# A change to a kernel

A Trainium2 kernel in raw Bass. Each change is traced through the code before it is run; then its result is given, and at the end why.

## The inputs

From the reference program:

~~~python
D_MODEL = 1024
BATCH = 1
SEQ = 512
DEPTH = 2
MEM_LEN = 256
N_EVEN = (DEPTH + 1) // 2
N_ODD = DEPTH // 2
MIX_WIDTH = D_MODEL
EPS = 1e-6
Q_BLOCK = 128
HGRN_DIM = 128
HGRN_WIDTH = MIX_WIDTH // 2
HGRN_HEADS = HGRN_WIDTH // HGRN_DIM
HGRN_CHUNK = 64
DIFF_WIDTH = MIX_WIDTH - HGRN_WIDTH
DIFF_HEADS = 4
DIFF_V_DIM = DIFF_WIDTH // DIFF_HEADS
DIFF_QK_DIM = DIFF_V_DIM // 2
FOX_WIDTH = MIX_WIDTH // 2
FOX_HEADS = 8
FOX_DIM = FOX_WIDTH // FOX_HEADS
CONV_CH = MIX_WIDTH - FOX_WIDTH
CONV_WIDTH = 31
XATTN_HEADS = 4
XATTN_DIM = D_MODEL // XATTN_HEADS
D_FF = 2816
EVEN_IN = 4 * HGRN_WIDTH + 3 * DIFF_WIDTH
EVEN_SPLITS = [HGRN_WIDTH, 2 * HGRN_WIDTH, 3 * HGRN_WIDTH, 4 * HGRN_WIDTH,
               4 * HGRN_WIDTH + DIFF_WIDTH, 4 * HGRN_WIDTH + 2 * DIFF_WIDTH]
ODD_IN = 3 * FOX_WIDTH + FOX_HEADS + 2 * CONV_CH
ODD_SPLITS = [FOX_WIDTH, 2 * FOX_WIDTH, 3 * FOX_WIDTH, 3 * FOX_WIDTH + FOX_HEADS,
              3 * FOX_WIDTH + FOX_HEADS + CONV_CH]
~~~

The reference program's inputs, by name, type and shape:

~~~text
x: float32 [1, 512, 1024]
mem: float32 [1, 256, 1024]
ffn_norm_pre: float32 [2, 2, 1024]
ffn_norm_post: float32 [2, 2, 1024]
ffn_w_gate: float32 [2, 2, 1024, 2816]
ffn_w_up: float32 [2, 2, 1024, 2816]
ffn_w_down: float32 [2, 2, 2816, 1024]
mix_norm_pre: float32 [2, 1024]
mix_norm_post: float32 [2, 1024]
even_w_in: float32 [1, 1024, 3584]
even_w_out: float32 [1, 1024, 1024]
hgrn_lb_logits: float32 [1, 512]
hgrn_norm_g: float32 [1, 512]
diff_lambda: float32 [1, 4, 64]
diff_norm_g: float32 [1, 512]
odd_w_in: float32 [1, 1024, 2568]
odd_w_out: float32 [1, 1024, 1024]
fox_f_bias: float32 [1, 8]
conv_w: float32 [1, 31, 512]
conv_b: float32 [1, 512]
conv_ln_g: float32 [1, 512]
conv_ln_b: float32 [1, 512]
xattn_norm_pre: float32 [2, 1024]
xattn_norm_post: float32 [2, 1024]
mem_norm_g: float32 [2, 1024]
xattn_w_q: float32 [2, 1024, 1024]
xattn_w_kv: float32 [2, 1024, 2048]
xattn_w_o: float32 [2, 1024, 1024]
~~~

## The kernel

This version passes the check below. Parts that the changes do not touch are left out, as marked.

~~~python
import math
from collections import Counter
import numpy as np
import concourse.bass as bass
from concourse import mybir
D = 1024
SEQ = 512
MEM = 256
FF = 2816
DEPTH = 2
assert (DEPTH + 1) // 2 == 1
P = 128
KT = D // P
# ... lines 14 to 17 left out
GC = 512
PK = 2
RAW_SLOTS = 4
SPLIT_SLOTS = 4
# ... lines 22 to 28 left out
QUADS = 3
# ... lines 30 to 33 left out
WOVEN_UNITS = ("B11", "T1", "T2", "B21", "T3", "B22", "T4")
WOVEN_SUMS = ("T1", "T2", "T3", "T4")
WOVEN_CORNERS = ("B11", "B12", "B22", "B21")
WOVEN_BY_DMA = ("B11", "B21", "B22")
# ... lines 38 to 52 left out
def stages():
    out = []
    def ffn(l, j):
        for n, (_, ng) in enumerate(FF_GROUPS):
            out.append(("gate_up", l, (j, n), ng, KT // PK))
            if n < len(FF_GROUPS) - 1:
                out.append(("quads", l, (j, n), 1, len(quad_pieces())))
            else:
                out.append(("down", l, (j, n), 2, ng))
    for l in range(DEPTH):
        ffn(l, 0)
        out.append(("even_in", l, None, 7, 4) if l % 2 == 0 else ("odd_in", l, None, 6, 4))
        late = l % 2
        out.append(("kv", l, None, KV_GROUPS - late, 2))
        out.append(("mix_out", l, "late_kv" if late else None, 2, 4))
        out.append(("xq", l, None, 2, 4))
        out.append(("xo", l, None, 2, 4))
        ffn(l, 1)
    return out
EVEN_COLS = [("a_f", 512), ("a_q", 0), ("a_g", 1536), ("a_i", 1024), ("b_q", 2048), ("b_k", 2560), ("b_v", 3072)]
ODD_COLS = [("d_g", 2056), ("c_f", 1536), ("d_a", 1544), ("c_q", 0), ("c_k", 512), ("c_v", 1024)]
TOKEN_MAJOR = ("a_i", "b_v", "c_v")
LEVELS = [64, 32, 16, 8, 4, 2, 1]
# ... lines 76 to 82 stand in the diff
    LAM_INIT = 0.8 - 0.6 * math.exp(-0.3 * 0)
    FLOAT = 4
    top = [(int(nc.sbuf_base) + 511) // 512 * 512]
    def place(name, shape, dt=f32, at=None, size=FLOAT):
        n = (int(np.prod(shape[1:])) * size + 31) // 32 * 32
        if at is None:
            at = top[0]
            top[0] += n
        assert at + n <= nc.sbuf_usable_end, (name, at + n - nc.sbuf_usable_end)
        return nc.alloc_sbuf_tensor_at(name, shape, dt, offset=at)
# ... lines 93 to 97 left out
    h = place("h", [P, TT, D])
    s_hi = place("s_hi", [P, 4, 4, HALF], f32r, h_at)
    y_at = top[0]
    y = place("y", [P, KT, SEQ])
    y_rows = place("y_rows", [P, TT, D], f32, y_at)
    corner_sums = place("corner_sums", [P, 4, 4, HALF], f32, y_at)
    x_at = top[0]
    xhi = place("xhi", [P, KT, SEQ], f32r)
    xlo = place("xlo", [P, KT, SEQ], f32r)
    raw = place("raw", [P, RAW_SLOTS, PK, GC])
    whi = place("whi", [P, SPLIT_SLOTS, PK, GC], f32r)
# ... lines 109 to 114 stand in the diff
    h_scratch = place("h_scratch", [P, D], f32, ring_at + D * FLOAT)
    rsb_at = top[0]
    rsb = place("rsb", [P, SEQ])
    c22 = place("c22", [P, 2, HALF], f32, rsb_at)
    ident = place("ident", [P, P])
# ... lines 120 to 200 left out
    pT_hi = [place(f"pT_hi{n}", [P, 2, 2 * MT, HALF], f32r, at(c)) for n, c in enumerate((NB, 10240))]
    pT_lo = [place(f"pT_lo{n}", [P, 2, 2 * MT, HALF], f32r, at(c)) for n, c in enumerate((3 * NB, 12288))]
    xv_hi = [place(f"xv_hi{n}", [P, MT, D], f32r, at(c)) for n, c in enumerate((7 * NB + 1024, 0))]
    xv_lo = [place(f"xv_lo{n}", [P, MT, D], f32r, at(c)) for n, c in enumerate((4 * NB, UN))]
    xq_hi = place("xq_hi", [P, TT, SEQ], f32r, y_at)
    xk_hi = place("xk_hi", [P, TT, MEM], f32r, y_at + NB * FLOAT)
    xq_lo = [place(f"xq_lo{n}", [P, TT, SEQ], f32r, at(c)) for n, c in enumerate((5 * NB, UN + NB))]
    xk_lo = [place(f"xk_lo{n}", [P, TT, MEM], f32r, at(c)) for n, c in enumerate((2 * NB, UN + 5 * NB + 3072))]
    PS = nc.alloc_psum_tensor("ps", [P, 8, 512], f32)
    flat = lambda t: t.rearrange("p a b -> p (a b)")
# ... lines 211 to 213 left out
    blocks_of = lambda b0, b1: PS[:, b0:b1, :].rearrange("p a (b j) -> p (a b) j", j=P)
    def sem(name):
        return nc.alloc_semaphore(name)
    x_loaded = [sem("first_half_loaded"), sem("second_half_loaded")]
    mem_loaded, rows_loaded, rest_loaded, small_loaded, stored = map(sem, (
# ... lines 219 to 225 stand in the diff
    bank_free = [sem("even_banks_free"), sem("odd_banks_free")]
    vector_step, scalar_step, pool_step = map(sem, ("vector_step", "scalar_step", "pool_step"))
    consts_ready, tables_ready, vec_ready, rest_ready, mem_squared, mem_scaled, memT_ready, lam_exp = map(sem, (
        "consts_ready", "tables_ready", "vec_ready", "rest_ready", "mem_squared", "mem_scaled", "memT_ready", "lam_exp"))
    transposed, x_transposed, post_gain_loaded, post_gain_used = map(sem, (
        "transposed", "x_transposed", "post_gain_loaded", "post_gain_used"))
    h_ready, xhi_ready, xlo_ready, m_hi_ready, m_lo_ready = map(sem, (
        "h_ready", "xhi_ready", "xlo_ready", "m_hi_ready", "m_lo_ready"))
    h_squared, ring_squared, ring_summed = map(sem, ("h_squared", "ring_squared", "ring_summed"))
    var_ready, rstd_ready, rstd_in_split, mean_ready, spread_ready, spread_used = map(sem, (
        "var_ready", "rstd_ready", "rstd_in_split", "mean_ready", "spread_ready", "spread_used"))
    pre_gain_loaded, rows_gained = sem("pre_gain_loaded"), sem("rows_gained")
    gate_scaled, up_scaled, gate_silu, product_ready, sums_ready, mid_hi_ready, mid_lo_ready = map(sem, (
        "gate_scaled", "up_scaled", "gate_silu", "product_ready", "sums_ready", "mid_hi_ready", "mid_lo_ready"))
    w11_loaded, w12_loaded, w21_loaded, combined, product_done, product_read, product_copied = map(sem, (
        "w11_loaded", "w12_loaded", "w21_loaded", "combined", "product_done", "product_read", "product_copied"))
    tile_done, y_ready, y_squared, proj_ready, v_ready, y_mixed = map(sem, (
        "tile_done", "y_ready", "y_squared", "proj_ready", "v_ready", "y_mixed"))
    scores_ready, negmax_ready, exp_done, probs_ready = map(sem, (
        "scores_ready", "negmax_ready", "exp_done", "probs_ready"))
    probsT_ready, probsT_copied, o_ready, o_copied = map(sem, (
        "probsT_ready", "probsT_copied", "o_ready", "o_copied"))
    head_scaled, kv_copied, recip_ready = sem("head_scaled"), sem("kv_copied"), sem("recip_ready")
    half_read = sem("half_read")
    squares_added = sem("squares_added")
    pT_hi_ready, pT_lo_ready, xv_hi_ready, xv_lo_ready = map(sem, (
        "pT_hi_ready", "pT_lo_ready", "xv_hi_ready", "xv_lo_ready"))
    xk_hi_ready, xk_lo_ready, xq_hi_ready, xq_lo_ready = map(sem, (
        "xk_hi_ready", "xk_lo_ready", "xq_hi_ready", "xq_lo_ready"))
    softplus_ready, level_diff, level_exp, level_ready, level_scores, level_merged = map(sem, (
        "softplus_ready", "level_diff", "level_exp", "level_ready", "level_scores", "level_merged"))
    decay_ready, cross_ready, cross_scores, cross_copied, cum_ready, cum_hi_ready, cum_lo_ready = map(sem, (
        "decay_ready", "cross_ready", "cross_scores", "cross_copied", "cum_ready", "cum_hi_ready", "cum_lo_ready"))
    sigmoid_ready, conv_ready, conv_added, conv_summed, conv_centred, conv_scaled = map(sem, (
        "sigmoid_ready", "conv_ready", "conv_added", "conv_summed", "conv_centred", "conv_scaled"))
    y_silu, cv_scaled = sem("y_silu"), sem("cv_scaled")
    input_var_ready, input_rstd_ready, rows_scaled = map(sem, ("input_var_ready", "input_rstd_ready", "rows_scaled"))
    STAGES = stages()
    R21, R22, R11, R12 = range(4)
# ... lines 265 to 270 stand in the diff
    SCALED_AT = [n + 2 for n in SPREAD_AT]
    HI_AT = [n + 1 for n in SCALED_AT[:4]]
    ADDED = 4
    TOKENS = [slice(0, HALF), slice(HALF, SEQ)]
# ... lines 275 to 286 left out
    def group_pieces(kind, g, n, arg=None, l=0):
# ... lines 288 to 290 left out
        return sum(group_pieces(kind, g, n, arg, l) for g in range(ng))
# ... lines 292 to 296 left out
    def gain_of(kind, l, arg):
        return {"even_in": MIX_PRE, "odd_in": MIX_PRE, "xq": X_PRE}[kind] + l * KT if kind != "gate_up" else \
            FFN_PRE + (2 * l + arg[0]) * KT
    def ends_sublayer(kind, arg):
        return kind in ("mix_out", "xo", "down")
    def post_gain_rows(kind, l, arg):
        if kind == "down":
            return A["ffn_norm_post"][l, arg[0]:arg[0] + 1]
        return A["mix_norm_post" if kind == "mix_out" else "xattn_norm_post"][l:l + 1]
# ... lines 306 to 309 left out
    def opens(n_stage):
        return n_stage + 1 < len(STAGES)
    def tile(t):
        return slice(t * P, (t + 1) * P)
# ... lines 314 to 349 stand in the diff
        eng.wait_ge(raw_full[n % RAW_SLOTS], 32 * (n // RAW_SLOTS + 1))
    pass_of = {base: k for k, (base, _, _) in enumerate(passes)}
    units_at = {base + i: (k, units) for k, (base, _, _) in enumerate(passes) for i, units in enumerate(quad_pieces())}
    READS = ["P1", "P2", "P5", "P6", "P3a", "P3b", "P7a", "P7b", "P4a", "P4b"]
# ... lines 354 to 357 left out
    def product_out(k, name):
        pairs = sum(opening(i) for i in range(k))
        if opening(k) and name in COPIES:
            return product_copied, len(COPIES) * pairs + 1 + COPIES.index(name)
        own = [n for n in READS if not (opening(k) and n in COPIES)]
        return product_read, len(READS) * k - len(COPIES) * pairs + 1 + own.index(name)
# ... lines 364 to 383 left out
    for kind, l, arg, ng, n in STAGES:
# ... lines 385 to 394 left out
    class Engine:
# ... lines 396 to 399 left out
        def run(self, ins, s=None, n=1):
            s = self.chain if s is None else s
            self.made[s.name] += n
            ins.then_inc(s, n)
            self.last = (s, self.made[s.name])
        def own(self):
            self.eng.wait_ge(*self.last)
        def await_(self, s, n=1):
            self.seen[s.name] += n
            self.eng.wait_ge(s, self.seen[s.name])
        def release_banks(self):
            self.eng.wait_ge(*self.last).then_inc(bank_free[self.group % 2], 1)
        def group_done(self):
            self.eng.wait_ge(pieces_used, self.piece + SPLIT_SLOTS)
# ... lines 414 to 420 left out
    def _(sp):
        def load_x(half):
            sp.dma_start(h[:, 2 * half:2 * half + 2, :],
                         A["x"][0][half * HALF:(half + 1) * HALF].rearrange("(t p) d -> p t d", p=P)).then_inc(x_loaded[half], 16)
        def load_rest():
            r = 0
            for name in ("mem_norm_g", "hgrn_norm_g", "diff_norm_g", "conv_b", "conv_ln_g", "conv_ln_b"):
                src = A[name].rearrange("l (k p) -> (l k) p", p=P)
                sp.dma_start(rows[r:r + src.shape[0], 1, :], src).then_inc(rest_loaded, 16)
                r += src.shape[0]
            sp.dma_start(rows[0:CONV_W * CONV_T, 2, :],
                         A["conv_w"][0].rearrange("w (c p) -> (w c) p", p=P)).then_inc(rest_loaded, 16)
            sp.dma_start(mem_in[:], A["mem"][0].rearrange("(t p) d -> p t d", p=P)).then_inc(mem_loaded, 16)
            sp.dma_start(lam_in[:], A["diff_lambda"].broadcast_to([P, 4, 64])).then_inc(small_loaded, 16)
            with nc.allow_non_contiguous_dma("eight biases, one to a partition"):
                sp.dma_start(fbias[:, 0:1], A["fox_f_bias"].rearrange("o h -> h o")).then_inc(small_loaded, 16)
# ... lines 437 to 444 stand in the diff
            base, _, q0 = passes[k]
            w = A["ffn_w_down"][l, j]
            if k == 0:
                sp.wait_ge(memT_ready, 1)
            else:
                await_lo(sp, passes[k - 1][0] + len(quad_pieces()) - 1)
                if q0 == 0:
                    sp.wait_ge(pieces_used, base - 4 * FF_GROUPS[0][1] + 1 + SPLIT_SLOTS)
            for n in corners:
                t, loaded, odd, c0 = ((w11, w11_loaded, 1, 0), (w12, w12_loaded, 1, GC), (w21, w21_loaded, 0, 0))[n]
                for q in range(QUADS):
                    k0 = (2 * (q0 + q) + odd) * P
                    sp.dma_start(t[:, q, :], w[k0:k0 + P, c0:c0 + GC]).then_inc(loaded, 16)
        def last_corner(w, k0, n):
            def halves(slot):
                for i in range(n):
                    yield raw[:, slot, i, :], w[k0 + 2 * i * P:k0 + (2 * i + 1) * P, GC:D]
# ... lines 462 to 477 left out
        def four_rows(w, k0, c0):
            def halves(slot):
                dst = raw[:, slot].rearrange("p a (b n) -> p (a b) n", n=256)
# ... lines 481 to 484 left out
        def forget_rows(w, c0):
            def halves(slot):
                dst = raw[:, slot].rearrange("p a (b n) -> p (a b) n", n=P)
# ... lines 488 to 490 left out
            return halves
        def keep_h():
            kept[0] += 1
            sp.wait_ge(rows_scaled, TT * kept[0])
# ... lines 495 to 505 stand in the diff
            first_piece = piece
            if kind == "gate_up":
                j, n = arg
                g0 = FF_GROUPS[n][0]
                after = piece + stage_pieces(kind, l, arg, ng, np_)
                for g in range(ng):
                    for kp in range(4):
# ... lines 513 to 516 left out
                        if loads == RAW_SLOTS:
                            load_rest()
                        if woven(kind, l, arg, g):
                            w = A["ffn_w_gate" if WOVEN_CORNERS[kp][2] == "1" else "ffn_w_up"][l, j]
# ... lines 521 to 564 left out
            if ends_sublayer(kind, arg):
                sp.wait_ge(pieces_used, first_piece + 1 + SPLIT_SLOTS)
                if ended:
                    sp.wait_ge(post_gain_used, ended)
                if kind == "down" and scaled_rows("gate_up", l, arg):
                    restore_h()
                sp.dma_start(post_gain[:], post_gain_rows(kind, l, arg).broadcast_to([P, D])).then_inc(post_gain_loaded, 16)
                ended += 1
                if opens_scaled(n_stage):
                    _, l_next, (j_next, _), _, _ = STAGES[n_stage + 1]
                    sp.dma_start(pre_gain[:], A["ffn_norm_pre"][l_next, j_next:j_next + 1].broadcast_to([P, D])).then_inc(pre_gain_loaded, 16)
        assert piece == total_pieces
        parts = [(t, 0, D) for t in range(TT - 1)] + [(TT - 1, 0, D // 2), (TT - 1, D // 2, D)]
        for n, (t, c0, c1) in enumerate(parts):
            sp.wait_ge(h_ready, TT * (ended - 1) + n + 1)
            sp.dma_start(out[0, t * P:(t + 1) * P, c0:c1], h[:, t, c0:c1]).then_inc(stored, 16)
        sp.wait_ge(stored, 16 * len(parts))
    @block.gpsimd
    def _(pool):
# ... lines 584 to 591 left out
        E.run(g.memset(neg_half[:], -0.5))
        on_diagonal(ident[:], [[-1, P]])
        E.own()
        pool.wait_ge(*E.last).then_inc(consts_ready, 1)
        def power(n, c0=0, to=rstd, of=var):
# ... lines 597 to 604 stand in the diff
        def make_tables():
            on_diagonal(head_sel_f[:], [[-1, FOX_HEADS], [0, P]])
            on_diagonal(ident_bf[:], [[-1, P]])
            E.run(g.iota(position[:], pattern=[[1, SEQ]], base=0, channel_multiplier=0,
                         allow_small_or_imprecise_dtypes=True))
# ... lines 610 to 618 left out
            for n, L in enumerate(LEVELS):
# ... lines 620 to 632 left out
        for n_stage, (kind, l, arg, ng, np_) in enumerate(STAGES):
# ... lines 634 to 673 left out
    def _(act):
        E = Engine(act, scalar_step)
        a = nc.scalar.activation
        def split(n):
            slot = n % SPLIT_SLOTS
            if raw_of[n] is None:
                split_units(n, slot)
                return
            from_slot = raw_of[n] % RAW_SLOTS
            if n in sum_at:
                act.wait_ge(corners_summed, sum_at[n][0])
# ... lines 685 to 692 stand in the diff
                return
            hi, full = piece_rows(whi, slot, len(gains)), piece_rows(raw, from_slot, len(gains))
# ... lines 695 to 700 stand in the diff
            for i, (name, q) in enumerate(units):
                if name == "B11":
                    act.wait_ge(w11_loaded, loaded_corners(k))
                elif name == "B21":
                    act.wait_ge(w21_loaded, loaded_corners(k))
                elif name == "B22":
                    at_raw = first_raw + q // 2
                    act.wait_ge(raw_full[at_raw % RAW_SLOTS], 32 * (at_raw // RAW_SLOTS + 1))
                else:
                    act.wait_ge(combined, sum_made(k, name, q))
                if i == 0:
                    act.wait_ge(pieces_used, n + 1)
                last = a(whi[:, slot, i, :], unit_source(k, name, q), ACT.Copy)
            last.then_inc(hi_made, 1)
# ... lines 715 to 734 left out
        def square_tile(kind, bank, t, done):
            if t == TT - 1:
                act.wait_ge(pieces_used, done)
# ... lines 738 to 740 left out
        def close_sublayer(kind, n, n_stage):
# ... lines 742 to 744 left out
            if kind != "down":
                act.wait_ge(pieces_used, done)
# ... lines 747 to 753 left out
            def next_h(t):
                E.await_(h_ready)
                act.wait_ge(h_squared, E.made[h_squared.name])
# ... lines 757 to 811 left out
        def input_hi(k, ready=None):
            if ready is not None:
                E.await_(ready)
            E.run(a(xhi[:, k, :], y[:, k, :], ACT.Copy), xhi_ready)
        softplus_last = [None]
        def softplus_step(n):
# ... lines 818 to 821 left out
            elif n == 1:
                E.run(a(soft[:], soft[:], ACT.Exp, scale=-1.0))
            elif n == 2:
                E.run(a(soft[:], soft[:], ACT.Ln, bias=ones[:, 0:1]), softplus_ready)
# ... lines 826 to 831 stand in the diff
        def exponents_of(nk_of, probs):
            t0 = E.seen[probsT_ready.name]
            def exponents(i):
                E.await_(negmax_ready)
                if i >= 2:
# ... lines 837 to 852 left out
        def attention(n_steps, n_blocks, o_copy, exponents, probsT, meanwhile=None, kv_layer=None, started=False,
# ... lines 854 to 856 left out
            for i in range(n_steps + 2):
# ... lines 858 to 873 left out
                if kv_layer is not None and i - 1 in kv_at and kv_at.index(i - 1) % 2 == 1:
                    n = kv_at.index(i - 1)
                    act.wait_ge(pieces_used, base + n + 1 + SPLIT_SLOTS)
# ... lines 877 to 916 left out
        def plain_high(g, mids):
            act.wait_ge(product_ready, mids)
            a(plain_hi[:, 2 * g:2 * g + 2, :], paired(mid[:, 4:8, :]), ACT.Copy).then_inc(mid_hi_ready, 2)
        def block_high(g, mids):
            act.wait_ge(product_ready, mids)
            a(mid_hi[:, g, 4:7, :], mid[:, 4:7, :], ACT.Copy).then_inc(mid_hi_ready, 1)
        def sums_of_blocks_high(g, sums):
            act.wait_ge(sums_ready, sums)
            a(mid_hi[:, g, 0:4, :], mid[:, 0:4, :], ACT.Copy).then_inc(mid_hi_ready, 1)
# ... lines 926 to 935 left out
        def weave(w, group, mids, held_mid):
# ... lines 937 to 939 left out
            def keep(unit, dst, src):
                act.wait_ge(pieces_used, base + unit + 1 + SPLIT_SLOTS)
                a(dst, src, ACT.Copy).then_inc(product_kept, 1)
# ... lines 943 to 965 left out
            act.wait_ge(pieces_used, base + len(WOVEN_UNITS) + SPLIT_SLOTS)
            a(c21, x_out, ACT.Silu).then_inc(gate_silu, 1)
        mids = sums = 0
        for n_stage, (kind, l, arg, ng, np_) in enumerate(STAGES):
# ... lines 970 to 1016 left out
            if kind == "quads":
                k = pass_of[base_piece - 2]
                def copy(name):
                    if opening(k):
                        src, dst, done = product_at(k, name, E.group)
                        if done is None:
                            act.wait_ge(pieces_used, passes[k][0] + len(quad_pieces()) + SPLIT_SLOTS)
# ... lines 1024 to 1166 left out
            if kind == "odd_in":
# ... lines 1168 to 1186 left out
                act.wait_ge(pieces_used, E.piece + 1 + SPLIT_SLOTS)
# ... lines 1188 to 1208 left out
    def _(dve):
        E = Engine(dve, vector_step)
        v = nc.vector
        def split(n):
            slot = n % SPLIT_SLOTS
            if raw_of[n] is None:
                dve.wait_ge(hi_made, n + 1)
# ... lines 1216 to 1220 left out
            from_slot = raw_of[n] % RAW_SLOTS
# ... lines 1222 to 1224 left out
            if gains is None:
                dve.wait_ge(hi_made, n + 1)
                v.tensor_tensor(flat(wlo[:, slot]), flat(raw[:, from_slot]), flat(whi[:, slot]).bitcast(f32),
                                SUB).then_inc(lo_made, 1)
                return
            dve.wait_ge(hi_made, n + 1)
            lo, hi, full = [piece_rows(t, at_slot, len(gains)) for t, at_slot in ((wlo, slot), (whi, slot), (raw, from_slot))]
            for k, c in enumerate(gains):
                last = v.scalar_tensor_tensor(out=lo[:, k, :], in0=full[:, k, :], scalar=vec[:, c:c + 1],
                                              in1=hi[:, k, :].bitcast(f32), op0=MUL, op1=SUB)
            last.then_inc(lo_made, 1)
        def sum_corners(n):
            if n not in sum_at:
                return
            count, name, unit, corner = sum_at[n]
            b11, b12, b22, b21 = [raw[:, corner[c] % RAW_SLOTS] for c in WOVEN_CORNERS]
            if name == "T1":
                await_raw(dve, corner["B11"])
                await_raw(dve, corner["B12"])
                ins = v.tensor_tensor(flat(b12), flat(b12), flat(b11), SUB)
            if name == "T2":
                await_raw(dve, corner["B22"])
                await_lo(dve, unit["T1"])
                ins = v.tensor_tensor(flat(b12), flat(b22), flat(b12), SUB)
            if name == "T3":
                await_lo(dve, unit["B11"])
# ... lines 1251 to 1260 stand in the diff
                split(E.piece + LOOKAHEAD)
                sum_corners(E.piece + LOOKAHEAD + 1)
            E.piece += 1
        def variance(src, n, cols):
            E.run(v.tensor_scalar(var[:, 0:cols], src, 1.0 / n, EPS, MUL, ADD), var_ready)
# ... lines 1266 to 1269 left out
        def input_lo(k, src=None):
            E.await_(xhi_ready)
            E.run(v.tensor_tensor(xlo[:, k, :], y[:, k, :] if src is None else src, xhi[:, k, :].bitcast(f32), SUB),
# ... lines 1273 to 1286 left out
        def memory_lo(l, ks=range(KT)):
# ... lines 1288 to 1293 left out
        def reads_of(k, group):
            def read(name):
                src, dst, done = product_at(k, name, group)
                if done is None:
                    dve.wait_ge(pieces_used, passes[k][0] + len(quad_pieces()) + SPLIT_SLOTS)
# ... lines 1299 to 1302 left out
                elif E.made[product_read.name]:
                    dve.wait_ge(product_read, E.made[product_read.name])
# ... lines 1305 to 1311 left out
        def t2_sums(k, q0, n):
            base, first_raw, _ = passes[k]
            at_raw = first_raw + q0 // 2
            await_lo(dve, base + piece_of(quad_units().index(("T1", q0 + n - 1))))
            dve.wait_ge(combined, len(SUMS) * k + 1)
            dve.wait_ge(raw_full[at_raw % RAW_SLOTS], 32 * (at_raw // RAW_SLOTS + 1))
            E.run(v.tensor_tensor(w12[:, q0:q0 + n, :], raw[:, at_raw % RAW_SLOTS, 0:n, :], w12[:, q0:q0 + n, :], SUB), combined)
        def t3_sums(k, q0, n):
            await_lo(dve, passes[k][0] + piece_of(quad_units().index(("B11", q0 + n - 1))))
            dve.wait_ge(combined, sum_made(k, "T2", q0))
            E.run(v.tensor_tensor(w11[:, q0:q0 + n, :], w12[:, q0:q0 + n, :], w11[:, q0:q0 + n, :], SUB), combined)
        def t4_sums(k, q0, n):
            await_lo(dve, passes[k][0] + piece_of(quad_units().index(("B21", q0 + n - 1))))
# ... lines 1325 to 1356 left out
        def close_sublayer(kind, n, n_stage):
# ... lines 1358 to 1377 left out
            def add_second(t):
                if kind != "down":
                    return
                if t == TT - 1:
                    dve.wait_ge(pieces_used, done + n)
# ... lines 1383 to 1386 left out
            def weigh(t):
                result_variance(t)
                made = gained(t, 1, second)
# ... lines 1390 to 1395 left out
            def update(t, made, parts=1):
                dve.wait_ge(*made)
# ... lines 1398 to 1404 left out
            def gain_rows(t):
                if t == 0:
                    E.await_(pre_gain_loaded, 16)
                dve.wait_ge(h_ready, E.made[h_ready.name])
                E.run(v.tensor_tensor(y_rows[:, t, :], h[:, t, :], pre_gain[:], MUL), rows_gained)
            if kind == "down":
                dve.wait_ge(pieces_used, done)
# ... lines 1412 to 1428 left out
            if not opens(n_stage):
                update(0, take(0))
                update(1, take(1))
                made = take(2)
# ... lines 1433 to 1440 left out
            if opens_scaled(n_stage):
# ... lines 1442 to 1451 left out
                made = take(2)
# ... lines 1453 to 1455 left out
                made = weigh(3)
# ... lines 1457 to 1468 left out
            made = take(1)
# ... lines 1470 to 1474 left out
            made = take(2)
            add_second(3)
            update(2, made)
            made = weigh(3)
# ... lines 1479 to 1525 left out
        dve.wait_ge(consts_ready, 1).then_inc(lo_made, RAW_SLOTS)
# ... lines 1527 to 1587 left out
        def plain_low(g, mids):
            dve.wait_ge(mid_hi_ready, 2 * mids)
            v.tensor_tensor(plain_lo[:, 2 * g:2 * g + 2, :], paired(mid[:, 4:8, :]),
                            plain_hi[:, 2 * g:2 * g + 2, :].bitcast(f32), SUB).then_inc(mid_lo_ready, 2)
        def block_sums(mids):
# ... lines 1593 to 1600 left out
            v.tensor_tensor(mid[:, S4, :], a12, mid[:, S2, :], SUB).then_inc(sums_ready, 1)
        def block_low(g, mids):
            dve.wait_ge(mid_hi_ready, 2 * mids - 1)
            v.tensor_tensor(mid_lo[:, g, 4:7, :], mid[:, 4:7, :], mid_hi[:, g, 4:7, :].bitcast(f32),
                            SUB).then_inc(mid_lo_ready, 1)
        def sums_of_blocks_low(g, mids):
            dve.wait_ge(mid_hi_ready, 2 * mids)
            v.tensor_tensor(mid_lo[:, g, 0:4, :], mid[:, 0:4, :], mid_hi[:, g, 0:4, :].bitcast(f32),
                            SUB).then_inc(mid_lo_ready, 1)
        def token_sums(step):
# ... lines 1611 to 1626 left out
            if step == 6:
                dve.wait_ge(s_made, E.made[s_made.name])
# ... lines 1629 to 1634 left out
        def weave(w, group, mids, held_mid):
# ... lines 1636 to 1639 left out
            def unit_done(name):
                dve.wait_ge(pieces_used, base + WOVEN_UNITS.index(name) + 1 + SPLIT_SLOTS)
# ... lines 1642 to 1658 left out
            v.tensor_tensor(c11[:], y_out, c11[:], ADD).then_inc(c11_ready, 1)
# ... lines 1660 to 1662 left out
            v.tensor_tensor(c22[:], x_out, c22[:], ADD).then_inc(c22_ready, 1)
# ... lines 1664 to 1677 left out
        for n_stage, (kind, l, arg, ng, np_) in enumerate(STAGES):
# ... lines 1679 to 1772 left out
            for g in range(straight(kind, ng)):
# ... lines 1774 to 1848 left out
                else:
# ... lines 1850 to 1853 left out
                    scale = {"c_q": 0.125}.get(name, 0.0625 if kind == "xq" else None)
# ... lines 1855 to 1995 left out
            if kind == "odd_in":
# ... lines 1997 to 2009 left out
                for c in range(1, CONV_T):
                    dve.wait_ge(ring_squared, KT + c + 1)
# ... lines 2012 to 2026 left out
            if kind == "xq":
# ... lines 2028 to 2032 left out
                def output_lo(n):
                    b, m = divmod(n, 2)
                    ks = slice(4 * (b // 2) + 2 * m, 4 * (b // 2) + 2 * m + 2)
# ... lines 2036 to 2049 left out
    def _(pe):
# ... lines 2051 to 2056 left out
        def kv_piece(l, base, i):
            g, kp = divmod(i, 2)
            weights(base + i)
            if kp == 0:
# ... lines 2061 to 2064 left out
                else:
                    E.seen[m_lo_ready.name] += KT
                    pe.wait_ge(m_lo_ready, E.seen[m_lo_ready.name])
            slot = (base + i) % SPLIT_SLOTS
            wh, wl = [t[:, slot].rearrange("p a (b n) -> p (a b) n", n=256) for t in (whi, wlo)]
# ... lines 2070 to 2079 left out
            last.then_inc(pieces_used, 1)
# ... lines 2081 to 2125 left out
        def quads(k, m0):
# ... lines 2127 to 2133 left out
            def step(unit, t, block, bank, fresh, frees=False, ends=False):
# ... lines 2135 to 2140 left out
                hi, lo = mid_hi[:, q, block, toks], mid_lo[:, q, block, toks]
                out = PS[:, bank + t, :]
                opening = mm(out, hi, wlo[:, slot, i, :], start=fresh, stop=False, skip_group_check=True)
                if held[0]:
                    opening.then_inc(pieces_used, 1)
# ... lines 2146 to 2148 left out
                if frees and unit == len(units) - 1:
                    last.then_inc(pieces_used, 1)
# ... lines 2151 to 2153 left out
                elif frees:
                    last.then_inc(pieces_used, 1)
# ... lines 2156 to 2189 left out
        def last_group(bank, n_kp, src_hi, src_lo, ready, opens, rows):
# ... lines 2191 to 2195 left out
            for kp in range(lead):
                piece(kp, range(TT)).then_inc(pieces_used, 1)
# ... lines 2198 to 2205 left out
            for kp in range(lead, lead + 2):
                piece(kp, (2, 3)).then_inc(pieces_used, 1)
# ... lines 2208 to 2217 left out
            for kp in range(lead + 2, n_kp):
                piece(kp, (3,)).then_inc(pieces_used, 1)
            E.piece += n_kp
        def first_group(ended, rows=False):
# ... lines 2222 to 2247 left out
            for kp in range(whole):
                pe.wait_ge(xlo_ready, ready + 2 * TT)
                piece(kp, TOKENS[1], stop=kp == whole - 1).then_inc(pieces_used, 4 - kp if kp == whole - 1 else 1)
# ... lines 2251 to 2299 left out
        def weights(n):
            await_lo(pe, n)
        def feature_major(slot, kp, n_kp, bank, src_hi, src_lo, k_of, n=SEQ):
# ... lines 2303 to 2309 left out
        def token_major(slot, kp, n_kp, bank, src_hi, src_lo, tiles):
            for i in range(PK):
                k = 2 * kp + i
                for t in tiles:
                    toks = slice(t * P, (t + 1) * P)
                    last = three(PS[:, bank + t, :], src_hi[:, k, toks], src_lo[:, k, toks],
                                 whi[:, slot, i, :], wlo[:, slot, i, :], kp + i == 0,
                                 kp == n_kp - 1 and i == PK - 1)
            return last
        def forget_gates(slot, bank):
            w = [t[:, slot].rearrange("p a (b n) -> p (a b) n", n=P) for t in (whi, wlo)]
            for k in range(KT):
                last = three(PS[:, bank, :], w[0][:, k, :], w[1][:, k, :], xhi[:, k, :], xlo[:, k, :],
                             k == 0, k == KT - 1)
            return last
        def weave(w, bank):
            base, x, y, z = woven_base[w], bank, bank + 1, bank + 2
            if E.made["s_used"] == 0 or w == woven_first_of(w):
                E.made["s_used"] += 1
                pe.wait_ge(s_lo_ready, 4 * E.made["s_used"])
            corner_of = {"B11": (0, 0), "B21": (4, 0), "T4": (4, 1)}
            sum_of = {"T1": 0, "T2": 1, "T3": 2, "B22": 3}
# ... lines 2332 to 2338 stand in the diff
                    hi, lo = s_hi[:, sum_of[name]], s_low(sum_of[name])
                for k in range(4):
                    for c in range(2):
                        cols = slice(c * P, (c + 1) * P)
                        last = three(PS[:, bank, c * HALF:(c + 1) * HALF], wh[:, k, cols], wl[:, k, cols],
                                     hi[:, k, :], lo[:, k, :], start and k == 0 and c == 0,
                                     stop and k == 3 and c == 1, skip_group_check=True)
                last.then_inc(pieces_used, 1)
            unit("B11", x, True, True)
            unit("T1", z, True, True)
            pe.wait_ge(product_kept, 3 * w + 1)
            unit("T2", x, False, True)
            unit("B21", y, True, True)
            pe.wait_ge(product_kept, 3 * w + 3)
            unit("T3", x, False, True)
            unit("B22", z, False, True)
# ... lines 2355 to 2357 left out
        pe.wait_ge(consts_ready, 1).then_inc(pieces_used, SPLIT_SLOTS)
# ... lines 2359 to 2378 left out
        for n_stage, (kind, l, arg, ng, np_) in enumerate(STAGES):
# ... lines 2380 to 2387 left out
            if kind == "gate_up":
                def body(base, group):
                    bank = 4 * (group % 2)
                    for kp in range(4):
# ... lines 2392 to 2394 left out
                        feature_major(slot, kp, 4, bank, xhi, xlo, lambda a_, b_: 2 * a_ + b_).then_inc(pieces_used, 1)
# ... lines 2396 to 2421 left out
            for g in range(straight(kind, ng)):
                wait_banks(E.group)
                if kind == "mix_out" and g == 1:
                    pe.wait_ge(*((head_scaled, KT) if l % 2 == 0 else (conv_scaled, CONV_T)))
# ... lines 2426 to 2446 left out
                for n_piece in range(n_kp):
# ... lines 2448 to 2459 left out
                    else:
                        pe.wait_ge(xlo_ready, x_ready + (KT if name == "c_f" else (4, 4, 8, 8)[kp] if kind == "xo" else 2 * kp + 2))
# ... lines 2462 to 2464 left out
                    last.then_inc(pieces_used, 1)
# ... lines 2466 to 2512 left out
            if kind == "even_in":
# ... lines 2514 to 2517 left out
                def b_piece(p):
# ... lines 2519 to 2525 left out
                    last.then_inc(pieces_used, 1)
# ... lines 2527 to 2586 left out
                def meanwhile(i):
# ... lines 2588 to 2590 left out
                    if i in SQUARES_AT:
                        pe.wait_ge(head_scaled, 4 + SQUARES_AT.index(i))
# ... lines 2593 to 2680 left out
def kernel(**inputs):
    import concourse.bacc as bacc
    from concourse.bass_utils import run_bass_kernel_spmd
    nc = bacc.Bacc("TRN2", target_bir_lowering=False, num_devices=1, dynamic_dma_scratch_size=2048)
    arrays, tensors = {}, {}
    for name in INPUTS:
        a = np.ascontiguousarray(inputs[name])
        arrays[name + "_dram"] = a
# ... lines 2689 to 2694 stand in the diff
~~~

## The check

Each version is built for the chip and then run in the instruction-level simulator with its race detector on. The run must end, and the outputs must be finite and agree with the reference within bounds. A version can fail by a data race, a semaphore race, a deadlock, NaN or inf, wrong values, a read of memory that it has not written, or a refusal by the build. The simulator fills memory that was never written with NaN and refuses most reads of bytes that still belong to an earlier tile.

## Change 1, to the kernel above

~~~diff
--- before.py
+++ after.py
@@ -76,7 +76,7 @@
 CROSS = [(1, 0), (2, 1), (3, 2), (2, 0), (3, 1), (3, 0)]
 CROSS_SLOT = [0, 2, 1, 3]
 O_BANK = [6, 7, 4, 5]
-def build(nc, A, out, h_kept):
+def build(nc, A, out, h_kept, mem_kept):
     f32, f32r, bf16, i8 = mybir.dt.float32, mybir.dt.float32r, mybir.dt.bfloat16, mybir.dt.int8
     ALU, ACT, AX = mybir.AluOpType, mybir.ActivationFunctionType, mybir.AxisListType
     MUL, ADD, SUB = ALU.mult, ALU.add, ALU.subtract
@@ -109,6 +109,7 @@
     wlo = place("wlo", [P, SPLIT_SLOTS, PK, GC], f32r)
     memT_at = top[0]
     memT = place("memT", [P, KT, MEM])
+    lo_aside = place("lo_aside", [P, 2, PK, GC], f32r, memT_at)
     ring_at = top[0]
     ring = place("ring", [P, 4, SEQ])
     y_scratch = place("y_scratch", [P, 2, GC], f32, ring_at)
@@ -219,7 +220,8 @@
         "mem_loaded", "rows_loaded", "rest_loaded", "small_loaded", "stored"))
     raw_full = [sem(f"raw_full{i}") for i in range(RAW_SLOTS)]
     hi_made, lo_made, pieces_used = map(sem, ("hi_made", "lo_made", "pieces_used"))
-    raw_added = [sem(f"raw_added{i}") for i in range(SPLIT_SLOTS)]
+    raw_added = [sem(f"{name.lower()}_added") for name in WOVEN_BY_DMA]
+    negated, mem_stored, mem_back = map(sem, ("negated", "mem_stored", "mem_back"))
     corners_summed, s_made, s_hi_ready, s_lo_ready = map(sem, ("corners_summed", "s_made", "s_hi_ready", "s_lo_ready"))
     h_stored, h_back = sem("h_stored"), sem("h_back")
     product_kept, c11_ready, c11_silu, c22_ready = map(sem, ("product_kept", "c11_ready", "c11_silu", "c22_ready"))
@@ -265,6 +267,7 @@
     S_HELD_IN = [R22, R11, R21, R12]
     S_MADE = [0, 2, 1, 3]
     S_HIGH_AT = [6, 7, 8, 9]
+    low_part = lambda n: lo_aside[:, lo_by_dma[n][1]] if n in lo_by_dma and lo_by_dma[n][1] < 2 else wlo[:, n % SPLIT_SLOTS]
     s_low = lambda s: s_lo_early[:, s] if s < 3 else s_lo_last[:]
     SQUARES_AT = [5, 9, 13]
     SPREAD_AT = [1, 2, 3, 4, 6, 10, 14]
@@ -314,36 +317,39 @@
     def columns(g):
         return slice(g * GC, (g + 1) * GC)
     raw_of, raw_split, passes = [], [], []
-    sum_at, corner_unit, corner_raw, lo_by_dma, woven_base, woven_group = {}, {}, {}, set(), [], {}
+    sum_at, lo_by_dma, woven_base, woven_group = {}, {}, [], {}
     for n_stage, (kind, l, arg, ng, n) in enumerate(STAGES):
         if kind != "quads":
             for g in range(ng):
                 if not woven(kind, l, arg, g):
                     for _ in range(group_pieces(kind, g, n, arg, l)):
                         raw_of.append(len(raw_split))
-                        raw_split.append((len(raw_of) - 1,))
+                        raw_split.append(("lo", len(raw_of) - 1))
                     continue
                 base, raw0 = len(raw_of), len(raw_split)
                 unit = {name: base + i for i, name in enumerate(WOVEN_UNITS)}
                 corner = {name: raw0 + i for i, name in enumerate(WOVEN_CORNERS)}
-                held_in = {"B11": "B11", "B21": "B21", "B22": "B22", "T1": "B12", "T2": "B12", "T3": "B11", "T4": "B12"}
+                held_in = {"B11": "B11", "B21": "B21", "B22": "B22", "T1": "B12", "T2": "B12", "T3": "B11", "T4": "B21"}
                 raw_of += [corner[held_in[name]] for name in WOVEN_UNITS]
-                raw_split += [(unit["T3"],), (unit["T4"],), (unit["B22"],), (unit["B21"], unit["T4"])]
                 for name in WOVEN_SUMS:
                     sum_at[unit[name]] = len(sum_at) + 1, name, unit, corner
-                lo_by_dma |= {unit[name] for name in WOVEN_BY_DMA}
+                raw_split += [("lo", unit["T3"]), ("sum", unit["T4"]), ("lo", unit["B22"]), ("lo", unit["T4"])]
+                for i, name in enumerate(WOVEN_BY_DMA):
+                    lo_by_dma[unit[name]] = len(woven_base), i
                 woven_group[n_stage, g] = len(woven_base)
                 woven_base.append(base)
             continue
         place_of = lambda name, q: len(raw_of) + piece_of(quad_units().index((name, q)))
         passes.append((len(raw_of), len(raw_split), FF_GROUPS[arg[1]][0]))
-        raw_split += [(place_of("B22", min(q + 1, QUADS - 1)),) for q in range(0, QUADS, 2)]
+        raw_split += [("lo", place_of("B22", min(q + 1, QUADS - 1))) for q in range(0, QUADS, 2)]
         raw_of += [None] * n
     def woven_first_of(w):
         return w // len(WOVEN) * len(WOVEN)
     def await_lo(eng, n):
         if n in lo_by_dma:
-            eng.wait_ge(raw_added[n % SPLIT_SLOTS], 16 * sum(m in lo_by_dma for m in range(n % SPLIT_SLOTS, n + 1, SPLIT_SLOTS)))
+            w, i = lo_by_dma[n]
+            eng.wait_ge(raw_added[i], 16 * (w + 1))
+            eng.wait_ge(hi_made, n + 1)
         else:
             eng.wait_ge(lo_made, RAW_SLOTS + sum(m not in lo_by_dma for m in range(n + 1)))
     def await_raw(eng, n):
@@ -437,8 +443,11 @@
         def load(n, halves):
             slot = n % RAW_SLOTS
             if n >= RAW_SLOTS:
-                for m in raw_split[n - RAW_SLOTS]:
+                made, m = raw_split[n - RAW_SLOTS]
+                if made == "lo":
                     await_lo(sp, m)
+                else:
+                    sp.wait_ge(corners_summed, sum_at[m][0])
             for dst, src in halves(slot):
                 sp.dma_start(dst, src).then_inc(raw_full[slot], 16)
         def load_corners(k, l, j, corners=range(3)):
@@ -495,11 +504,17 @@
             for half in range(2):
                 sp.dma_start(h_kept[half * HALF:(half + 1) * HALF].rearrange("(t p) d -> p t d", p=P),
                              h[:, 2 * half:2 * half + 2, :]).then_inc(h_stored, 16)
+            if kept[0] == 1:
+                sp.wait_ge(m_lo_ready, KT)
+                sp.dma_start(mem_kept.rearrange("(k p) n -> p k n", p=P), memT[:]).then_inc(mem_stored, 16)
         def restore_h():
             sp.wait_ge(h_stored, 32 * kept[0])
             for half in range(2):
                 sp.dma_start(h[:, 2 * half:2 * half + 2, :],
                              h_kept[half * HALF:(half + 1) * HALF].rearrange("(t p) d -> p t d", p=P)).then_inc(h_back, 16)
+            if l == 1 and arg[0] == 0:
+                sp.wait_ge(mem_stored, 16)
+                sp.dma_start(memT[:], mem_kept.rearrange("(k p) n -> p k n", p=P)).then_inc(mem_back, 16)
         kept = [0]
         piece = ended = loads = 0
         for n_stage, (kind, l, arg, ng, np_) in enumerate(STAGES):
@@ -597,8 +612,9 @@
             E.await_(var_ready)
             E.run(g.tensor_tensor(to[:, c0:c0 + n], of[:, c0:c0 + n], neg_half[:, 0:n], ALU.pow), rstd_ready)
         def add_raw(n):
-            pool.wait_ge(hi_made, n + 1)
-            g.dma_start(wlo[:, n % SPLIT_SLOTS], raw[:, raw_of[n] % RAW_SLOTS], accum_op=ADD).then_inc(raw_added[n % SPLIT_SLOTS], 16)
+            w, i = lo_by_dma[n]
+            pool.wait_ge(negated, len(WOVEN_BY_DMA) * w + i + 1)
+            g.dma_start(low_part(n), raw[:, raw_of[n] % RAW_SLOTS], accum_op=ADD).then_inc(raw_added[i], 16)
         def input_power(t):
             E.await_(input_var_ready)
             E.run(g.tensor_tensor(rstd_in[:, t:t + 1], var_in[:, t:t + 1], neg_half[:, 0:1], ALU.pow), input_rstd_ready)
@@ -685,8 +701,9 @@
             else:
                 await_raw(act, raw_of[n])
             act.wait_ge(pieces_used, n + 1)
-            if n in lo_by_dma:
-                a(flat(wlo[:, slot]), flat(raw[:, from_slot]), ACT.Copy, scale=-1.0)
+            for m in (n, n + 1):
+                if m in lo_by_dma and (m == n) == (lo_by_dma[m][1] != 1):
+                    negate(m)
             gains = piece_gain[n]
             if gains is None:
                 a(flat(whi[:, slot]), flat(raw[:, from_slot]), ACT.Copy).then_inc(hi_made, 1)
@@ -695,6 +712,14 @@
             for k, c in enumerate(gains):
                 last = a(hi[:, k, :], full[:, k, :], ACT.Copy, scale=vec[:, c:c + 1])
             last.then_inc(hi_made, 1)
+        def negate(n):
+            w, i = lo_by_dma[n]
+            await_raw(act, raw_of[n])
+            if i < 2 and w:
+                act.wait_ge(pieces_used, woven_base[w - 1] + WOVEN_UNITS.index(WOVEN_BY_DMA[i]) + 1 + SPLIT_SLOTS)
+            if (w, i) == (0, 0):
+                act.wait_ge(mem_stored, 16)
+            a(flat(low_part(n)), flat(raw[:, raw_of[n] % RAW_SLOTS]), ACT.Copy, scale=-1.0).then_inc(negated, 1)
         def split_units(n, slot):
             k, units = units_at[n]
             _, first_raw, _ = passes[k]
@@ -826,6 +851,8 @@
             if n < 3:
                 softplus_last[0] = E.last
         def memory_input(l, ks=range(KT)):
+            if l == 1 and 0 in ks:
+                act.wait_ge(mem_back, 16)
             for k in ks:
                 E.run(a(m_hi[l % 2][:, k, :], memT[:, k, :], ACT.Copy,
                         scale=vec[:, MEM_G + l * KT + k:MEM_G + l * KT + k + 1]), m_hi_ready)
@@ -1251,10 +1278,10 @@
                 dve.wait_ge(corners_summed, count - 1)
                 ins = v.tensor_tensor(flat(b11), flat(b12), flat(b11), SUB)
             if name == "T4":
-                await_raw(dve, corner["B21"])
+                await_lo(dve, unit["B21"])
                 await_lo(dve, unit["T2"])
                 dve.wait_ge(corners_summed, count - 1)
-                ins = v.tensor_tensor(flat(b12), flat(b21), flat(b12), SUB)
+                ins = v.tensor_tensor(flat(b21), flat(b21), flat(b12), SUB)
             ins.then_inc(corners_summed, 1)
         def split_next():
             if E.piece + LOOKAHEAD < total_pieces:
@@ -2332,7 +2359,7 @@
             def unit(name, bank, start, stop):
                 n = base + WOVEN_UNITS.index(name)
                 weights(n)
-                wh, wl = [t[:, n % SPLIT_SLOTS].rearrange("p a (b n) -> p (a b) n", n=256) for t in (whi, wlo)]
+                wh, wl = [t.rearrange("p a (b n) -> p (a b) n", n=256) for t in (whi[:, n % SPLIT_SLOTS], low_part(n))]
                 if name in corner_of:
                     hi, lo = [token_half(t, *corner_of[name]) for t in (xhi, xlo)]
                 else:
@@ -2689,6 +2716,7 @@
         tensors[name] = nc.dram_tensor(name + "_dram", a.shape, mybir.dt.from_np(a.dtype), kind="ExternalInput").ap()
     out = nc.dram_tensor("out_dram", (1, SEQ, D), mybir.dt.float32, kind="ExternalOutput").ap()
     h_kept = nc.dram_tensor("h_kept", (SEQ, D), mybir.dt.float32).ap()
-    build(nc, tensors, out, h_kept)
+    mem_kept = nc.dram_tensor("mem_kept", (D, MEM), mybir.dt.float32).ap()
+    build(nc, tensors, out, h_kept, mem_kept)
     r = run_bass_kernel_spmd(nc, [arrays], core_ids=[0])
     return r.results[0]["out_dram"]
~~~

### Trace

1. The hunks in order.
- `build` gains `mem_kept`.
- `lo_aside`, [P, 2, PK, GC] f32r, is laid over `memT`.
- `raw_added` becomes three semaphores, one per DMA corner. `negated`, `mem_stored` and `mem_back` are new.
- `low_part(n)` picks `lo_aside` for B11 and B21, and the `wlo` slot otherwise.
- T4 moves from raw B12 to raw B21. `raw_split` holds one ("lo" or "sum", piece) pair. `lo_by_dma` becomes a dict. `await_lo` also waits on `hi_made`.
- `load` takes a `corners_summed` wait for the B12 slot.
- `keep_h` stores `memT` once, and `restore_h` brings it back once.
- `add_raw` waits on `negated`.
- Scalar `split` calls `negate`, for B21 one piece early.
- `memory_input(1)` waits on `mem_back`.
- The T4 sum writes b21.
- PE reads `low_part(n)`.
- `kernel` makes the DRAM tensor.

2. Space. `memT` takes 8·256·4 = 8192 bytes a partition, and `lo_aside` takes 2·2·512·4 = 8192. The overlay ends exactly at `ring_at`. `place` with `at` given does not move `top`, so nothing else shifts.

3. Is each operand legal? `negate` is a scalar Copy from SBUF f32 to SBUF f32r, the form used on `wlo` before. The accumulating DMA stays on Pool, which the Trainium skill requires of accumulation. `mem_kept` viewed as "(k p) n -> p k n" gives [128, 8, 256], the shape of `memT`. Partitions are in dim 0 on both sides.

4. Does every DMA corner get negated once, in the order of the `negated` counts? Pieces from base are B11 0, T1 1, T2 2, B21 3, T3 4, B22 5, T4 6.
- n = base: m = n, i = 0, True == True, so B11 is negated.
- n = base+2: m = n+1, i = 1, False == False, so B21 is negated.
- n = base+3: m = n, i = 1, True == False, so nothing happens.
- n = base+5: i = 2, so B22 is negated.
- n = base−1: m = base, i = 0, False == True, so nothing happens.

The counts are 3w+1, 3w+2, 3w+3, which are the values `add_raw` awaits.

5. Can the early B21 negate hang? It stands in `split(T2)` after `corners_summed` for T2, and awaits raw B21. That load, raw0+3, needs only the release of raw0−1, an earlier piece. If raw0−1 is the preceding weave's B21, its release is lo of that weave's T4, which precedes this base. No cycle appears.

6. May T4 overwrite b21? B21 raw is read by the negate, the high copy and the accumulate. The T4 sum does `await_lo(dve, unit["B21"])`, which waits for `raw_added[1]` at 16(w+1) and `hi_made` at base+4. The high copy comes after the negate on Scalar, and the DMA is covered by its full count of 16, which the Trainium skill names as the point at which all data has landed. b12 holds T2, and `await_lo(T2)` is kept. The overwrite is ordered.

7. Does the added wait in T4 close a cycle through Vector? T4's sum is issued after `split(B22)`, hence after `split(T3)`, whose low part waits for `hi_made` at base+5. So `hi_made` at base+4 is already met. The accumulate needs `negated` at 3w+2, made before T2's high copy. Pool's call positions are left out, so its queue cannot be followed; nothing printed makes it wait on T4.

8. Are raw slots released soundly?
- B11 waits for lo T3, whose sum waited for lo B11.
- B12 waits for `corners_summed` of T4. That sum reads b12 last, after T3 read it and after T2's low part.
- B22 waits for its own accumulate and high copy. The high copy follows T2's on Scalar, which waited for T2's sum, the other reader of b22.
- B21 waits for lo T4, which now reads b21.

All four slots have their last reader covered.

9. Is each `lo_aside` part free at the next weave? Take w = 1 right after w = 0, bases b and b+7. B11's negate waits for `pieces_used` at b+0+1+4 = b+5. B21's waits for b+3+1+4 = b+8. With four initial credits, these mean PE has finished pieces b and b+3. For a middle or last w the formula is the same with `woven_base[w-1]`. B22 uses the `wlo` slot after `pieces_used` at n+1, so piece n−4 is finished.

10. Can a `raw_added` value be met by wrong increments? Each corner has its own semaphore. The next accumulate on it follows a negate that follows PE's use, and PE awaited the former 16. Only one is ever in flight, as the Trainium skill advises. `lo_made` still skips DMA pieces by dict membership.

11. Does the first overwrite of `memT` lose anything? The order is `m_lo_ready` at KT, then the store, then `mem_stored` 16, then the negate of (0, 0). All eight layer 0 splits are finished before the store, and `memT` was fully written before them. B21 of w = 0 follows on Scalar after its own (0, 0) wait. If the first weave stood before layer 0's memory split, this would hang. `WOVEN` and `scaled_rows` are left out; `opens_scaled` names a gate_up stage that follows an ended sublayer.

12. Is the restore ordered against PE reading `lo_aside`? `restore_h` runs in the `ends_sublayer` branch after `sp.wait_ge(pieces_used, first_piece + 1 + SPLIT_SLOTS)`, so the first down piece is used and every woven piece before it is used. The accumulates were awaited by PE. `mem_stored` 16 precedes the DRAM read. `l` and `arg` are the loop variables of the same function, so the condition selects layer 1, first FFN.

13. Who reads `memT` afterwards? `memory_input(1)` waits for `mem_back` 16 at k = 0, and the Vector low part follows it through `m_hi_ready`. A hang would need that call to stand before the layer 1 down stage; its call sites are left out. The later weave in layer 1 overwrites `memT` after the kv pieces, which consumed `m_lo`, are used.

14. Is another tensor laid at `memT_at`? The name existed already, and lines 120 to 200 are left out. No printed tensor other than `lo_aside` uses it.

15. Weighing: the riskiest access is the restore into `memT` over the low parts, closed by the down-stage `pieces_used` wait, with `mem_back` guarding the reader. The residual risk is a hang from unseen placement of `memory_input(1)` or of the Pool calls, or an unseen alias. No printed line leads to a failure, so a pass is expected.

Verdict before the run: it passes the check (chance of passing: 74 in 100).

### Result

The version passed the check.

## Why change 1 passed

A near version failed with a data race:

~~~text
RaceCondition: Single-core race (core 0)
READ(whi_59) without proper synchronization with prior op WRITE(whi_59) which is Activation instruction #618, but this READ is only synchronized with Activation instructions through #617.
Prior Instruction I-3140 : ACT Activation out=[dt.float32r@whi_59_set+2048:[[4096, 128], [1, 1024]]] in=[dt.float32@raw_58_set+2048:[[4096, 128], [1, 1024]], 0, 1, 0] func=ActivationFunctionType.Copy  update:S[hi_made]++1
[cut]
~~~

From that version to this one:

~~~diff
--- before.py
+++ after.py
@@ -350,4 +350,5 @@
             w, i = lo_by_dma[n]
             eng.wait_ge(raw_added[i], 16 * (w + 1))
+            eng.wait_ge(hi_made, n + 1)
         else:
             eng.wait_ge(lo_made, RAW_SLOTS + sum(m not in lo_by_dma for m in range(n + 1)))
~~~

The place most easily broken is PE's read of `whi` for the three DMA corners. The old `add_raw` waited for `hi_made`, so `raw_added` also implied that the high copy was done. Now `add_raw` waits only for `negated`, and Scalar increments that before it makes the high copy. For B21 the negation comes one piece earlier still. `raw_added` therefore proves the low part and nothing about `whi`.

`weights(n)` calls `await_lo(pe, n)`, and the line `eng.wait_ge(hi_made, n + 1)` restores the missing order. The same line orders the reload of the raw B22 slot after the high copy that reads it. For Vector's T4 overwrite of b21 it only repeats an order that Vector already has: its `split` of T3, issued earlier, waited for `hi_made` at base+5.

The near version differs in that line alone. Its message names an unsynchronized read of `whi_59` against the high copy I-3140, Activation #618, which updates `hi_made`; order was known only through #617. The reader is cut from the message. It is likely PE's matmul for a DMA corner. The message does not say what #617 is: just before the high copy stands the negation for B11 and B22, but T2's high copy may stand there for B21, whose negation is issued in T2's split. The rule, a read needs a wait or an explicit drain that covers its writer's completion, fits the message; the broken implication comes from the code.

On a chip. No chip run of this version is shown, and a pass in the simulator leaves that open.

The trace in hindsight. The forecast was right, but the access the near version broke was never followed. Steps 6 and 8 use the `hi_made` wait for T4 and the B22 reload; no step ties it to PE's read of `whi`, and step 15 ranks the restore of `memT` as riskiest instead.

Step 5 is false in "needs only the release of raw0−1". SP issues its loads in order, so the waits for raw0−4, raw0−3 and raw0−2 stand before it too. After a preceding weave those are lo of T3, `corners_summed` of T4 and lo of B22, all of earlier pieces, so the finding holds.

Steps 7, 11, 13 and 14 leaned on left-out lines. The pass settles, for the simulator, the Pool order, the first store, the `memory_input(1)` placement and the feared alias.

To carry over. When a DMA's trigger moves from one producer's semaphore to an earlier one, list every read or overwrite that used the DMA's completion as proof of the other producer's instruction, and check that each is still ordered after that instruction.
